# A change to a kernel

A Trainium2 kernel in Tile. Each change is traced through the code before it is run; then its result is given, and at the end why.

## The inputs

From the reference program:

~~~python
D_MODEL = 1024
BATCH = 1
SEQ = 1024
DEPTH = 2
CHUNK = 64
Q_BLOCK = 128
RMS_EPS = 1e-6
SUBLN_EPS = 1e-5
D_MIX = D_MODEL
D_FF = 4 * D_MODEL
DA_WIDTH = D_MIX // 4
DA_V = 64
DA_HEADS = DA_WIDTH // DA_V
DA_QK = DA_V // 2
MLA_WIDTH = D_MIX // 4
MLA_V = 64
MLA_HEADS = MLA_WIDTH // MLA_V
MLA_NOPE = 64
MLA_ROPE = 32
MLA_Q_LORA = D_MODEL // 4
MLA_KV_LORA = D_MODEL // 8
ROPE_THETA = 10000.0
SSM_WIDTH = D_MIX - DA_WIDTH - MLA_WIDTH
SSM_HEAD_DIM = 64
SSM_HEADS = SSM_WIDTH // SSM_HEAD_DIM
SSM_GROUPS = 2
SSM_STATE = 64
CONV_WIDTH = 4
CONV_CH = SSM_WIDTH + 2 * SSM_GROUPS * SSM_STATE
IN_SIZES = (DA_WIDTH, DA_WIDTH, DA_WIDTH, MLA_Q_LORA, MLA_KV_LORA, MLA_ROPE, SSM_WIDTH, CONV_CH, SSM_HEADS)
D_IN = sum(IN_SIZES)
kernel_name = 'hybrid_chunk_causal_parallel_heads'
~~~

The reference program's inputs, by name, type and shape:

~~~text
x: float32 [1, 1024, 1024]
c: float32 [1, 1024]
positions: int32 [1, 1024]
w_ada: float32 [2, 1024, 6144]
b_ada: float32 [2, 6144]
norm_g: float32 [2, 4, 1024]
w_in: float32 [2, 1024, 2472]
diff_lambda: float32 [2, 4, 32]
diff_subln_g: float32 [2, 64]
mla_q_norm_g: float32 [2, 256]
w_uq: float32 [2, 256, 384]
mla_kv_norm_g: float32 [2, 128]
w_ukv: float32 [2, 128, 512]
conv_w: float32 [2, 4, 768]
conv_b: float32 [2, 768]
dt_bias: float32 [2, 8]
a_log: float32 [2, 8]
d_skip: float32 [2, 8]
ssm_norm_g: float32 [2, 512]
w_out: float32 [2, 1024, 1024]
w_up: float32 [2, 1024, 4096]
w_down: float32 [2, 4096, 1024]
~~~

## The kernel

This version passes the check below. Parts that the changes do not touch are left out, as marked.

~~~python
import math
from contextlib import ExitStack, contextmanager
import numpy as np
import concourse.bass as bass
import concourse.tile as tile
from concourse import mybir
from concourse.masks import make_identity
F32 = mybir.dt.float32
F32R = mybir.dt.float32r
I32 = mybir.dt.int32
AF = mybir.ActivationFunctionType
ALU = mybir.AluOpType
AX = mybir.AxisListType
P = 128
T = 1024
NT = T // P
D = 1024
KD = D // P
DEPTH = 2
FF = 4096
D_IN = 2472
RMS_EPS = 1e-6
SUBLN_EPS = 1e-5
UPFRONT, UPPLUS = 8, 0
LC = 2
GROUPS = [4] + [2] * 12 + [4]
C_Q, C_K, C_V, C_CQ, C_CKV, C_KR, C_Z, C_XBC, C_DT = 0, 256, 512, 768, 1024, 1152, 1184, 1696, 2464
SLOT = 2048
R_WORDS = 9 * SLOT + 2 * 8 * 1024
F_WORDS = 14848
INV_FREQ = [float(v) for v in (
    np.float32(1) / (np.float32(10000) ** (np.arange(0, 32, 2).astype(np.float32) / np.float32(32)))
).astype(np.float32)]
class Arena:
    def __init__(self, t, words):
        self.t, self.words = t, words
        self.free = [(0, words)]
        self.ptr = 0
        self.live = {}
    def _take(self, n, top):
        if top:
            for i in range(len(self.free) - 1, -1, -1):
                a, m = self.free[i]
                if m >= n:
                    self._cut(i, a + m - n, n)
# ... lines 46 to 49 left out
        for i in order:
            a, m = self.free[i]
            lo = max(a, self.ptr) if a + m - max(a, self.ptr) >= n else a
            if m >= n:
                self._cut(i, lo, n)
# ... lines 55 to 57 left out
    def _cut(self, i, lo, n):
        a, m = self.free.pop(i)
        parts = []
        if lo > a:
            parts.append((a, lo - a))
        if a + m > lo + n:
            parts.append((lo + n, a + m - lo - n))
        self.free[i:i] = parts
    def get(self, *shape, top=False):
        n = 1
        for s in shape:
            n *= s
        m = (n + 31) // 32 * 32
        lo = self._take(m, top)
        if lo is None:
            raise MemoryError(f"arena: {n} words of {self.free}, live {sorted(self.live.values())}")
        ap = self.t[:, lo:lo + n]
        if len(shape) == 2:
            ap = ap.rearrange("p (a b) -> p a b", b=shape[1])
        elif len(shape) == 3:
            ap = ap.rearrange("p (a b c) -> p a b c", b=shape[1], c=shape[2])
        elif len(shape) == 4:
            ap = ap.rearrange("p (a b c d) -> p a b c d", b=shape[1], c=shape[2], d=shape[3])
        self.live[id(ap)] = (lo, m, ap)
        return ap
    def put(self, *aps):
        for ap in aps:
            lo, m, _ = self.live.pop(id(ap))
            self.free.append((lo, m))
        self.free.sort()
        out = []
        for a, m in self.free:
            if out and out[-1][0] + out[-1][1] == a:
                out[-1] = (out[-1][0], out[-1][1] + m)
            else:
                out.append((a, m))
        self.free = out
def f32(ap):
    return ap.bitcast(F32)
def bcast(ap, n):
    return ap.unsqueeze(len(ap.shape)).to_broadcast(list(ap.shape) + [n])
class Net:
    def __init__(self, ctx, tc, ins):
# ... lines 101 to 103 left out
        pool = lambda name, bufs, **k: ctx.enter_context(tc.tile_pool(name=name, bufs=bufs, **k))
        self.const = pool("const", 1)
        self.small = pool("small", 4)
        self.psum2 = pool("psum2", 2, space=bass.MemoryType.PSUM)
        self.psum = None
        self.dram = pool("dram", 1, space=bass.MemoryType.DRAM)
        self.R = self.const.tile([P, R_WORDS], F32R, name="split")
        self.turn = {}
        self.F = Arena(self.const.tile([P, F_WORDS], F32, name="arena_f"), F_WORDS)
        self.ident = self.const.tile([P, P], F32, name="ident")
        make_identity(nc, self.ident)
    def bank(self, tag="b"):
        if tag not in self.banks:
            tag = "b"
        return self.psum.tile([P, 512], F32, tag=tag, name=f"bank_{tag}", bufs=self.banks[tag])
    @contextmanager
    def phase(self, **banks):
        with self.tc.tile_pool(name="psum", bufs=1, space=bass.MemoryType.PSUM, reuse_waits="tile") as self.psum:
            self.banks = banks
            yield
        self.psum = None
    def bank2(self):
        return self.psum2.tile([P, 1024], F32, tag="s", name="bank_s")
    def slot(self, i, *shape, off=0):
        n = math.prod(shape)
        ap = self.R[:, i * SLOT + off:i * SLOT + off + n]
        if len(shape) == 2:
            ap = ap.rearrange("p (a b) -> p a b", b=shape[1])
        elif len(shape) == 3:
            ap = ap.rearrange("p (a b c) -> p a b c", b=shape[1], c=shape[2])
        return ap
    def ring(self, name, slots, *shape):
        n = self.turn[name] = (self.turn.get(name, -1) + 1) % len(slots)
        i = slots[n]
        return self.slot(int(i), *shape, off=int((i % 1) * SLOT))
    def sm(self, n, tag, dt=F32):
        return self.small.tile([P, n], dt, tag=f"{tag}_{n}", name=f"{tag}_{n}")
    def rsqrt(self, ssq, n, scale, eps):
        nc = self.nc
        m = self.sm(n, "rs_m")
        nc.vector.tensor_scalar(m, ssq, scale, eps, op0=ALU.mult, op1=ALU.add)
        y = self.sm(n, "rs_y")
        nc.vector.tensor_scalar(y.bitcast(I32), m.bitcast(I32), -0.5, 1597463007.0, op0=ALU.mult, op1=ALU.add)
        nc.vector.tensor_scalar(m, m, -0.5, None, op0=ALU.mult)
        t = self.sm(n, "rs_t")
        for _ in range(3):
            if n == 1:
                nc.vector.scalar_tensor_tensor(t, in0=y, scalar=m, in1=y, op0=ALU.mult, op1=ALU.mult)
            else:
                nc.vector.tensor_mul(t, y, y)
                nc.vector.tensor_mul(t, t, m)
            nc.vector.scalar_tensor_tensor(y, in0=t, scalar=1.5, in1=y, op0=ALU.add, op1=ALU.mult)
        return y
    def rstd(self, ssq, y=None):
        nc = self.nc
        y, m, t = self.sm(1, "rstd_y") if y is None else y, self.sm(1, "rstd_m"), self.sm(1, "rstd_t")
        nc.scalar.activation(y, ssq, AF.Sqrt, bias=self.eps, scale=1.0 / D)
        nc.vector.tensor_scalar(m, ssq, -0.5 / D, -0.5 * RMS_EPS, op0=ALU.mult, op1=ALU.add)
        nc.vector.reciprocal(y, y)
        nc.vector.scalar_tensor_tensor(t, in0=y, scalar=m, in1=y, op0=ALU.mult, op1=ALU.mult)
        nc.vector.scalar_tensor_tensor(y, in0=t, scalar=1.5, in1=y, op0=ALU.add, op1=ALU.mult)
        return y
    def mm3(self, out, wh, wl, xh, xl, start, stop):
        mm = self.nc.tensor.matmul
        mm(out, wh, xh, start=start, stop=False)
        mm(out, wh, xl, start=False, stop=False)
        mm(out, wl, xh, start=False, stop=stop)
    def mlp(self, l, hT, y, bg, finish):
        nc, F = self.nc, self.F
# ... lines 173 to 176 left out
        def load_up(f):
            st = F.get(KD, P)
            nc.sync.dma_start(st, w_up[:, :, f * P:(f + 1) * P])
            i = free.pop(0)
            wu = self.slot(i, 2, KD, P)
            nc.scalar.copy(wu[:, 0], st)
            nc.vector.tensor_sub(wu[:, 1], st, f32(wu[:, 0]))
            F.put(st)
            return i, wu
        def up(wu, r, hf):
            sl = slice(hf * 512, hf * 512 + 512)
            ps = self.bank()
            for k in range(KD):
                self.mm3(ps, wu[:, 0, k], wu[:, 1, k], hh[:, k, sl], hl[:, k, sl], k == 0, k == KD - 1)
            t = F.get(512)
            nc.scalar.activation(t, ps, AF.Relu)
            nc.scalar.activation(r[:, 0, sl], t, AF.Square)
            nc.gpsimd.tensor_mul(t, t, t)
            nc.vector.tensor_sub(r[:, 1, sl], t, f32(r[:, 0, sl]))
            F.put(t)
        def load_down(f):
            st = F.get(D)
            nc.sync.dma_start(st, w_dn[f * P:(f + 1) * P, :])
            i = free.pop(0)
            wd = self.slot(i, 2, D)
            nc.scalar.copy(wd[:, 0], st)
            nc.vector.tensor_sub(wd[:, 1], st, f32(wd[:, 0]))
            F.put(st)
            return i, wd
        f0 = 0
        for g, size in enumerate(GROUPS):
# ... lines 208 to 211 left out
            if g == 0:
                wus = [load_up(f) for f in fs]
                rs = [(i, self.slot(i, 2, T)) for i in (free.pop(0) for _ in fs)]
                for hf in range(2):
                    for (_, wu), (_, r) in zip(wus, rs):
                        up(wu, r, hf)
                free.extend(i for i, _ in wus)
                rw = [(r, load_down(f)) for f, r in zip(fs, rs)]
                next(bg, None)
            else:
                for f in fs:
                    i, wu = load_up(f)
                    r = free.pop(0)
                    r = (r, self.slot(r, 2, T))
                    for hf in range(2):
                        up(wu, r[1], hf)
                    free.append(i)
                    rw.append((r, load_down(f)))
                    next(bg, None)
            for t in range(NT):
                tok = slice(t * P, t * P + P)
# ... lines 233 to 237 left out
                if g == 0:
                    nc.scalar.copy(y[:, t], ps)
                else:
                    nc.vector.tensor_add(y[:, t], y[:, t], ps)
                if last:
# ... lines 243 to 245 left out
    def setup(self):
        nc, C, F = self.nc, self.const, self.F
        self.tri = C.tile([P, P], F32, name="tri")
# ... lines 249 to 251 left out
        self.mask = C.tile([P, P], F32, name="mask")
        nc.vector.tensor_scalar(self.mask, self.tri, -1.0, 1.0e30, op0=ALU.add, op1=ALU.mult)
        m = F.get(192)
        nc.gpsimd.memset(m, 0.0)
        nc.gpsimd.memset(m[0:1, 0:64], -1.0e30)
        nc.gpsimd.memset(m[0:1, 128:192], 1.0)
        self.chunk = C.tile([P, 192], F32R, name="chunk_mask")
        nc.vector.tensor_copy(self.chunk, m)
        F.put(m)
        self.eps = C.tile([P, 1], F32, name="eps")
        nc.gpsimd.memset(self.eps, RMS_EPS)
        self.ones = C.tile([P, P], F32, name="ones")
        nc.gpsimd.memset(self.ones, 1.0)
        c8 = F.get(8)
        nc.sync.dma_start(c8, self.i["c"].rearrange("o (p k) -> (o p) k", k=8))
        e8 = F.get(8)
        nc.scalar.activation(e8, c8, AF.Exp, scale=-1.0)
        nc.vector.tensor_scalar(e8, e8, 1.0, None, op0=ALU.add)
        nc.vector.reciprocal(e8, e8)
        self.cond = C.tile([P, 8], F32, name="cond")
        nc.vector.tensor_mul(self.cond, c8, e8)
        F.put(c8, e8)
        self.cz = [C.tile([P, 2, P], F32, name=f"cz{n}") for n in range(2)]
        for b in self.cz:
            nc.gpsimd.memset(b, 0.0)
        self.binit = [C.tile([P, 256], F32, name=f"binit{n}") for n in range(2)]
        for b in self.binit:
            nc.gpsimd.memset(b, 0.0)
        dt = lambda name, shape, d=F32: self.dram.tile(shape, d, name=name)
        self.d_mod = dt("d_mod", [DEPTH, 6, D])
        self.d_x = [dt(f"d_x{n}", [T, D]) for n in range(2 * DEPTH - 1)]
        self.d_qk = [dt(f"d_qk{l}", [4, 2 * P, 2, T], F32R) for l in range(DEPTH)]
        self.d_xbc = [dt(f"d_xbc{l}", [6, P, T]) for l in range(DEPTH)]
        self.d_acs = [dt(f"d_acs{l}", [64, P]) for l in range(DEPTH)]
        self.d_c = [dt(f"d_c{l}", [T, 416]) for l in range(DEPTH)]
        self.d_cc = [dt(f"d_cc{l}", [T, D]) for l in range(DEPTH)]
    def rope_tables(self):
        nc, F = self.nc, self.F
        pi_ = self.small.tile([8, P], I32, tag="pos_i", name="pos_i", bufs=1)
        nc.sync.dma_start(pi_, self.i["positions"].rearrange("o (t p) -> (o t) p", p=P))
        pf = self.small.tile([8, P], F32, tag="pos_f", name="pos_f", bufs=1)
        nc.vector.tensor_copy(pf, pi_)
        ps = self.bank()
        nc.tensor.transpose(ps[:, 0:8], pf, self.ident[0:8, 0:8])
        pos = F.get(8)
        nc.vector.tensor_copy(pos, ps[:, 0:8])
        inv = F.get(16)
        for n, v in enumerate(INV_FREQ):
            nc.gpsimd.memset(inv[:, n:n + 1], v)
        a, n_ = F.get(8, 16), F.get(8, 16)
        nc.vector.tensor_mul(a, bcast(pos, 16), inv.unsqueeze(1).to_broadcast([P, 8, 16]))
        two_pi = 2.0 * math.pi
        parts, rest = [], two_pi
        for _ in range(3):
            q = 2.0 ** (math.floor(math.log2(rest)) - 7)
            v = math.floor(rest / q) * q
            parts.append(v)
            rest -= v
        parts.append(float(np.float32(rest)))
        magic = 12582912.0
        for mult in (4096.0, 1.0):
            nc.vector.tensor_scalar(n_, a, 1.0 / (two_pi * mult), magic, op0=ALU.mult, op1=ALU.add)
            nc.vector.tensor_scalar(n_, n_, -magic, None, op0=ALU.add)
            for v in parts:
                nc.vector.scalar_tensor_tensor(a, in0=n_, scalar=-v * mult, in1=a, op0=ALU.mult, op1=ALU.add)
        nc.vector.tensor_scalar(a, a, 3.1415925, -3.1415925, op0=ALU.min, op1=ALU.max)
        self.rcos = self.const.tile([P, 8, 2, 16], F32, name="rcos")
        self.rsin = self.const.tile([P, 8, 2, 16], F32, name="rsin")
        nc.scalar.activation(n_, a, AF.Sin, scale=0.5)
        nc.vector.tensor_mul(n_, n_, n_)
        nc.vector.tensor_scalar(self.rcos[:, :, 0, :], n_, -2.0, 1.0, op0=ALU.mult, op1=ALU.add)
        nc.vector.tensor_copy(self.rcos[:, :, 1, :], self.rcos[:, :, 0, :])
        nc.scalar.activation(self.rsin[:, :, 1, :], a, AF.Sin)
        nc.vector.tensor_scalar(self.rsin[:, :, 0, :], self.rsin[:, :, 1, :], -1.0, None, op0=ALU.mult)
        F.put(pos, inv, a, n_)
    def params(self, l):
        nc, I, F = self.nc, self.i, self.F
        p = {}
        rows = F.get(P)
        dma = nc.sync.dma_start
        dma(rows[0:24], I["conv_w"][l].rearrange("w (m c) -> (w m) c", c=P))
        dma(rows[24:30], I["conv_b"][l:l + 1].rearrange("o (m c) -> (o m) c", c=P))
        dma(rows[30:34], I["ssm_norm_g"][l:l + 1].rearrange("o (m c) -> (o m) c", c=P))
        dma(rows[34:36], I["mla_q_norm_g"][l:l + 1].rearrange("o (m c) -> (o m) c", c=P))
        dma(rows[36:37], I["mla_kv_norm_g"][l:l + 1])
        dma(rows[37:38, 0:64], I["diff_subln_g"][l:l + 1])
        dma(rows[37:38, 64:128], I["diff_subln_g"][l:l + 1])
        ps = self.bank()
        nc.tensor.transpose(ps[:, 0:38], rows[0:38], self.ident[0:38, 0:38])
        cols = self.const.tile([P, 38], F32, name=f"cols{l}")
        nc.vector.tensor_copy(cols, ps[:, 0:38])
        F.put(rows)
        lam0 = 0.8 - 0.6 * math.exp(-0.3 * l)
        nc.vector.tensor_scalar(cols[:, 0:30], cols[:, 0:30], 0.5, None, op0=ALU.mult)
        nc.vector.tensor_scalar(cols[:, 34:36], cols[:, 34:36], 96.0 ** -0.5, None, op0=ALU.mult)
        nc.vector.tensor_scalar(cols[:, 37:38], cols[:, 37:38], 1.0 - lam0, None, op0=ALU.mult)
        p["tap"] = lambda w, m: cols[:, w * 6 + m:w * 6 + m + 1]
        p["cb"] = lambda m: cols[:, 24 + m:25 + m]
        p["uq"] = [cols[:, 34:35], cols[:, 35:36]]
        p["ukv"] = cols[:, 36:37]
        p["out"] = [cols[:, 37:38]] * 2 + [None] * 2 + [cols[:, 30 + n:31 + n] for n in range(4)]
        h8 = self.const.tile([P, 24], F32, name=f"h8_{l}")
        for n, k in enumerate(("dt_bias", "a_log", "d_skip")):
            dma(h8[:, n * 8:n * 8 + 8], I[k][l:l + 1].to_broadcast([P, 8]))
        p["dtb"], p["a"], p["dsk"] = h8[:, 0:8], h8[:, 8:16], h8[:, 16:24]
        nc.scalar.activation(p["a"], p["a"], AF.Exp)
        lp = F.get(P)
        dma(lp, I["diff_lambda"][l:l + 1].rearrange("o a b -> o (a b)").to_broadcast([P, P]))
        l4 = lp.rearrange("p (x y d) -> p x y d", x=2, y=2)
        pr = F.get(2, 32)
        nc.vector.tensor_mul(pr, l4[:, :, 0, :], l4[:, :, 1, :])
        s2 = self.sm(2, "lam2")
        nc.vector.tensor_reduce(s2, pr, axis=AX.X, op=ALU.add)
        nc.scalar.activation(s2, s2, AF.Exp)
        nlam = self.const.tile([P, 1], F32, name=f"nlam{l}")
        nc.vector.scalar_tensor_tensor(nlam, in0=s2[:, 1:2], scalar=-lam0, in1=s2[:, 0:1], op0=ALU.add, op1=ALU.subtract)
        F.put(lp, pr)
        p["nlam"] = nlam
        return p
    def mod_chunk(self, l, sec, q, dst=None, W=256, on_pe=False):
        nc, F = self.nc, self.F
        c0 = sec * D + q * W
        w = F.get(8, W)
        nc.sync.dma_start(w, self.i["w_ada"][l].rearrange("(p k) n -> p k n", k=8)[:, :, c0:c0 + W])
        self.nmod = getattr(self, "nmod", -1) + 1
        b = self.binit[self.nmod % 2][:, 0:W]
        nc.sync.dma_start(b[0:1], self.i["b_ada"][l:l + 1, c0:c0 + W])
        acc = F.get(W)
        if on_pe:
            ps = self.bank("b")[:, 0:W]
            for k in range(8):
                nc.tensor.matmul(ps, self.cond[:, k:k + 1].to_broadcast([P, P]), w[:, k], start=k == 0, stop=False)
            nc.tensor.matmul(ps, self.ones, b, start=False, stop=True)
            F.put(w)
            yield
        else:
            for k in range(8):
                nc.vector.scalar_tensor_tensor(acc, in0=w[:, k], scalar=self.cond[:, k:k + 1], in1=b if k == 0 else acc,
                                               op0=ALU.mult, op1=ALU.add)
            F.put(w)
            yield
            ps = self.bank("t")[:, 0:W]
            nc.tensor.matmul(ps, self.ones, acc, start=True, stop=True)
        n = P if dst is not None else 1
        o = (dst if dst is not None else acc)[0:n]
        if sec in (0, 3):
            nc.scalar.copy(o, ps[0:n])
        else:
            g = F.get(W)
            row = {1: 0, 2: 1, 4: 2, 5: 3}[sec]
            src = self.i["norm_g"][l, row:row + 1, q * W:q * W + W]
            nc.sync.dma_start(g[0:n], src.to_broadcast([n, W]))
            if sec in (1, 4):
                nc.vector.scalar_tensor_tensor(o, in0=ps[0:n], scalar=1.0, in1=g[0:n], op0=ALU.add, op1=ALU.mult)
            else:
                nc.vector.tensor_mul(o, ps[0:n], g[0:n])
            F.put(g)
        if dst is None:
            nc.sync.dma_start(self.d_mod[l, sec:sec + 1, q * W:q * W + W], o)
        F.put(acc)
    def mod_stream(self, todo, per, lag=1):
        held = []
        for n, a in enumerate(todo):
            c = self.mod_chunk(*a)
            next(c)
            held.append(c)
            if len(held) > lag:
                next(held.pop(0), None)
            if n % per == per - 1:
                yield
        for c in held:
            next(c, None)
    @staticmethod
    def mod_rows(l, secs, W):
        return [(l, s, q, None, W) for s in secs for q in range(D // W)]
    def mod_load(self, l, sec, top=False):
        t = self.F.get(D, top=top)
        self.nc.sync.dma_start(t, self.d_mod[l, sec:sec + 1].to_broadcast([P, D]))
        return t
    def norm(self, x, a, b, xn):
        nc = self.nc
        ss = self.sm(1, "nss")
        nc.scalar.activation(xn, x, AF.Square, accum_out=ss)
        nc.vector.scalar_tensor_tensor(xn, in0=x, scalar=self.rstd(ss), in1=a, op0=ALU.mult, op1=ALU.mult)
        nc.gpsimd.tensor_add(xn, xn, b)
    def transp8(self, x, hi, lo, t, wide=False):
        nc = self.nc
        sl = slice(t * P, t * P + P)
        if wide:
            ps = self.bank2()
            for k in range(KD):
                nc.tensor.transpose(ps[:, k * P:k * P + P], x[:, k * P:k * P + P], self.ident)
            pv = ps.rearrange("p (k q) -> p k q", q=P)
            nc.scalar.copy(hi[:, :, sl], pv)
            nc.vector.tensor_sub(lo[:, :, sl], pv, f32(hi[:, :, sl]))
            return
        for k0 in (0, 4):
            ps = self.bank("t")
            for k in range(4):
                nc.tensor.transpose(ps[:, k * P:k * P + P], x[:, (k0 + k) * P:(k0 + k) * P + P], self.ident)
            pv = ps.rearrange("p (k q) -> p k q", q=P)
            nc.scalar.copy(hi[:, k0:k0 + 4, sl], pv)
            nc.vector.tensor_sub(lo[:, k0:k0 + 4, sl], pv, f32(hi[:, k0:k0 + 4, sl]))
    def get_hT(self):
        return self.slot(9, KD, T), self.slot(13, KD, T)
    def finish(self, y, src, g, dst, t, x, u, junk):
        nc = self.nc
        tok = slice(t * P, t * P + P)
        nc.sync.dma_start(x, src[tok])
        ss = self.sm(1, "fss")
        nc.scalar.activation(junk, y, AF.Square, accum_out=ss)
        nc.vector.scalar_tensor_tensor(u, in0=y, scalar=self.rstd(ss), in1=g, op0=ALU.mult, op1=ALU.mult)
        nc.gpsimd.tensor_add(x, x, u)
        nc.sync.dma_start(dst[tok], x)
    def load_w(self, w, cols, slot, eng=None):
        nc, F = self.nc, self.F
# ... lines 468 to 480 left out
        return wt
    def feat_major(self, wt, m, hT, hf):
        ps = self.bank()
        mm = slice(m * P, m * P + P)
        sl = slice(hf * 512, hf * 512 + 512)
        for k in range(KD):
            self.mm3(ps, wt[:, 0, k, mm], wt[:, 1, k, mm], hT[0][:, k, sl], hT[1][:, k, sl], k == 0, k == KD - 1)
        return ps
    def tok_major(self, wt, hT, t, n):
        ps = self.bank()[:, 0:n]
        sl = slice(t * P, t * P + P)
        for k in range(KD):
            self.mm3(ps, hT[0][:, k, sl], hT[1][:, k, sl], wt[:, 0, k], wt[:, 1, k], k == 0, k == KD - 1)
        return ps
    def in_proj(self, l, hT, st, bg, late):
        nc, F = self.nc, self.F
        w = self.i["w_in"][l]
        p = st["p"]
        pair = lambda m: [(C_Q + m * P, C_Q + m * P + P), (C_K + m * P, C_K + m * P + P)]
        run = lambda c, n=256: [(c, c + n)]
        chunks = [pair(0), run(C_V), run(C_CQ, 212), [(C_CQ + 212, C_Z), (C_DT, C_DT + 8)]]
        chunks += [run(C_XBC + c * 256) for c in range(3)] + [pair(1)] + [run(C_Z + c * 256) for c in range(2)]
        load = lambda c: self.load_w(w, chunks[c], 6 if c % 2 else 2, nc.gpsimd if c > 1 else nc.vector)
        wts = {0: load(0)}
        def ahead(c):
            if c + 1 < len(chunks):
                wts[c + 1] = load(c + 1)
            return wts.pop(c)
        def qk(m, wt, hf):
            for i in range(2):
                s = 32.0 ** -0.5 if i == 0 else 1.0
                ps = self.feat_major(wt, i, hT, hf)
                e = self.ring("pt", (8, 8.5), 2, 512)
                nc.scalar.activation(e[:, 0], ps, AF.Copy, scale=s)
                nc.vector.scalar_tensor_tensor(e[:, 1], in0=ps, scalar=s, in1=f32(e[:, 0]), op0=ALU.mult, op1=ALU.subtract)
                d = self.d_qk[l][:, m * P:m * P + P, i, hf * 512:hf * 512 + 512]
                d = d.rearrange("(h a) r c -> r h a c" if i == 0 else "(a h) r c -> r h a c", a=2)
                for a in range(2):
                    nc.gpsimd.dma_start(d[:, :, a], e)
                next(bg, None)
                yield 5.1
        wt = ahead(0)
        for hf in range(2):
            next(late, None)
            yield from qk(0, wt, hf)
        for _ in late:
            pass
        wt = ahead(1)
        for t in range(NT):
            ps = self.tok_major(wt, hT, t, 256)
            self.split_v(ps.rearrange("p (h e) -> p h e", e=64), st["vda"], t)
            if t % 2:
                next(bg, None)
                yield 5.1
        yield "attend"
        for c in range(2):
            wt = ahead(2 + c)
            for t in range(NT):
                ps = self.tok_major(wt, hT, t, 212)
                tok = slice(t * P, t * P + P)
                n = 212 - 8 * c
                e, j = F.get(212), F.get(212)
                nc.scalar.copy(e[:, 0:n], ps[:, 0:n])
                n0 = 44 if c else 212
                nc.scalar.activation(j[:, 0:n0], ps[:, 0:n0], AF.Square, accum_out=st["css"][:, c, t:t + 1])
                if c:
                    nc.vector.tensor_copy(st["dtr"][:, t], ps[:, 204:212])
                    nc.scalar.activation(j[:, 44:172], ps[:, 44:172], AF.Square, accum_out=st["css"][:, 2, t:t + 1])
                nc.sync.dma_start(self.d_c[l][tok, c * 212:c * 212 + n], e[:, 0:n])
                F.put(e, j)
                if t % 2:
                    next(bg, None)
                    yield 4.6
        first, scores, second, done = self.ssm(l, st)
        for c in range(3):
            wt = ahead(4 + c)
            for m2 in range(2):
                m = c * 2 + m2
                xr, acc = F.get(T + 4), F.get(T)
                nc.gpsimd.memset(xr[:, 0:4], 0.0)
                for hf in range(2):
                    ps = self.feat_major(wt, m2, hT, hf)
                    nc.scalar.copy(xr[:, 4 + hf * 512:516 + hf * 512], ps)
                    nc.scalar.activation(acc[:, hf * 512:hf * 512 + 512], ps, AF.Identity, bias=p["cb"](m), scale=p["tap"](3, m))
                    next(bg, None)
                    yield 5.1
                for j in range(3):
                    nc.vector.scalar_tensor_tensor(acc, in0=xr[:, 1 + j:1 + j + T], scalar=p["tap"](j, m), in1=acc,
                                                   op0=ALU.mult, op1=ALU.add)
                th = xr[:, 4:4 + T]
                nc.scalar.activation(th, acc, AF.Tanh)
                nc.vector.scalar_tensor_tensor(acc, in0=th, scalar=1.0, in1=acc, op0=ALU.add, op1=ALU.mult)
                nc.sync.dma_start(self.d_xbc[l][m], acc)
                F.put(xr, acc)
        wt = ahead(7)
        for hf in range(2):
            yield from qk(1, wt, hf)
        for _ in bg:
            pass
        yield "pairs"
        wz = [ahead(8), ahead(9)]
        held = first(0)
        yield 2.0
        for t in range(NT):
            ps = self.bank()
            tok = slice(t * P, t * P + P)
            for c in range(2):
                for k in range(KD):
                    self.mm3(ps[:, c * 256:c * 256 + 256], hT[0][:, k, tok], hT[1][:, k, tok], wz[c][:, 0, k], wz[c][:, 1, k],
                             k == 0, k == KD - 1)
            z = F.get(512)
            nc.scalar.activation(z, ps, AF.Tanh, scale=0.5)
            nc.vector.scalar_tensor_tensor(z, in0=z, scalar=1.0, in1=ps, op0=ALU.add, op1=ALU.mult)
            yield 5.1
            held = scores(t, held)
            yield 1.0
            new = first(t + 1) if t + 1 < NT else None
            yield 1.0
            if t + 1 == NT:
                yield "hidden"
            second(t, z, held)
            yield 5.0
            held = new
        done()
    def split_v(self, ps, v, t):
        self.nc.scalar.copy(v[:, :, t, 0:64], ps)
        self.nc.vector.tensor_sub(v[:, :, t, 64:128], ps, f32(v[:, :, t, 0:64]))
    def softmax(self, S, n, p, nm, ls):
        nc = self.nc
        nc.vector.tensor_reduce(nm, S[:, 0:n], axis=AX.X, op=ALU.max, negate=True)
        nc.scalar.activation(p[:, 0:n], S[:, 0:n], AF.Exp, bias=nm, accum_out=ls)
    def p_times_v(self, pa, pb, i, v, rl, out):
        nc, F = self.nc, self.F
        bk = self.bank("a")
        acc = bk[:, 0:256]
        for c in range(i + 1):
            last = c == i
            ps = self.bank("t")
            blocks = [(2 * c, pa), (2 * c, pb), (2 * c + 1, pb)] if last else \
                [(2 * c, pa), (2 * c, pb), (2 * c + 1, pa), (2 * c + 1, pb)]
            for n, (j, pt) in enumerate(blocks):
                nc.tensor.transpose(ps[:, n * P:n * P + P], pt[:, j * P:j * P + P], self.ident)
            w = len(blocks) * P
            e = self.ring("pt", (8, 8.5), 2, 512)
            nc.scalar.copy(e[:, 0, 0:w], ps[:, 0:w])
            nc.vector.tensor_sub(e[:, 1, 0:w], ps[:, 0:w], f32(e[:, 0, 0:w]))
            for jj in range(2):
                half = last and jj == 1
                for hl in range(2):
                    nc.tensor.matmul(acc[:, 128:256] if half else acc, v[:, 2 * c + jj],
                                     e[:, hl, 256:384] if half else e[:, hl, jj * 256:jj * 256 + 256],
                                     start=c == 0 and jj == 0 and hl == 0, stop=last and jj == 1 and hl == 1)
            if not last:
                yield
        o = F.get(256)
        nc.scalar.copy(o, acc)
        po = bk[:, 256:512]
        for t in range(2):
# ... lines 639 to 644 left out
    def da_head(self, l, h, st):
        nc, F = self.nc, self.F
        Q, K = [], []
# ... lines 648 to 654 left out
        rl = self.small.tile([P, 8, 2], F32, tag="da_rl", name="da_rl", bufs=2)
        v = st["vda"][:, h]
        def scores(i, pt):
            for t in (2 * i, 2 * i + 1):
# ... lines 659 to 661 left out
                for mp in range(2):
                    S = self.bank2()
# ... lines 664 to 696 left out
        held = iter(())
# ... lines 698 to 709 left out
    def lora(self, l, st):
        nc, F, I = self.nc, self.F, self.i
# ... lines 712 to 717 left out
        nc.scalar.activation(wukv, wukv, AF.Copy, scale=p["ukv"])
# ... lines 719 to 730 left out
        F.put(tmp, k0)
        def first(t):
            cn = F.get(384)
            nc.sync.dma_start(cn, self.d_c[l][t * P:t * P + P, 0:384])
            nc.vector.tensor_scalar(cn[:, 0:256], cn[:, 0:256], rq[:, t:t + 1], None, op0=ALU.mult)
            nc.vector.tensor_scalar(cn[:, 256:384], cn[:, 256:384], rkv[:, t:t + 1], None, op0=ALU.mult)
            ps = self.bank("t")[:, 0:384]
            for k in range(3):
                nc.tensor.transpose(ps[:, k * P:k * P + P], cn[:, k * P:k * P + P], self.ident)
            F.put(cn)
            cT = F.get(384)
            nc.scalar.copy(cT, ps)
            return cT
        def second(t, cT):
            pq = self.bank()[:, 0:384]
            for k in range(2):
# ... lines 747 to 768 left out
        def third(t, qk):
            tok = slice(t * P, t * P + P)
            for src, dst in zip(qk, (st["QT"][:, :, :, t % 2 * P:t % 2 * P + P], st["KT"][:, :, :, tok])):
                pt = self.bank("t")
                for h in range(4):
                    nc.tensor.transpose(pt[0:96, h * P:h * P + P], src[:, h], self.ident)
                pv = pt[0:96].rearrange("p (h q) -> p h q", q=P)
                nc.scalar.copy(dst[0:96, :, 0], pv)
                nc.vector.tensor_sub(dst[0:96, :, 1], pv, f32(dst[0:96, :, 0]))
                F.put(src)
        return first, second, third, lambda: F.put(kr, wuq, wukv)
    def mla(self, l, st, cc):
        nc, F = self.nc, self.F
        first, second, third, done = self.lora(l, st)
        a, b = {}, {}
        def scores(h, i, pt):
            QT, KT = st["QT"][:, h], st["KT"][:, h]
            ll, rl = self.sm(2, "ml_l"), self.sm(2, "ml_rl")
            for tt in range(2):
                n = P * (2 * i + tt + 1)
                tok = slice(tt * P, tt * P + P)
                S = self.bank2()
# ... lines 791 to 801 left out
        def values(h, i, pt):
            rl = pt.pop()
            yield from self.p_times_v(pt[0], pt[1], i, st["vml"][:, h], rl, cc[i][:, :, 256 + h * 64:320 + h * 64])
            F.put(*pt)
        def ahead(n, i):
            t = 2 * i
            if n == 0:
                a[t] = first(t)
            elif n == 1:
                a[t + 1] = first(t + 1)
                b[t] = second(t, a.pop(t))
            elif n == 2:
                b[t + 1] = second(t + 1, a.pop(t + 1))
        for n in range(3):
            ahead(n, 0)
            yield 2.0
        held, last = iter(()), None
        for i in range(4):
            for t in (2 * i, 2 * i + 1):
                third(t, b.pop(t))
                yield 2.0
                next(held, None)
            cc[i] = F.get(2, D, top=True)
            rows = self.d_cc[l][i * 256:i * 256 + 256].rearrange("(t p) e -> p t e", p=P)
            nc.sync.dma_start(cc[i][:, :, 0:256], rows[:, :, 0:256])
            nc.sync.dma_start(cc[i][:, :, 512:1024], rows[:, :, 512:1024])
            for h in range(4):
                pt = []
                for _ in scores(h, i, pt):
                    yield 2.0 + 2 * i
                    next(held, None)
                for _ in held:
                    yield 1.0
# ... lines 835 to 840 left out
            last = i
        done()
        for _ in held:
            yield 1.0
        yield last
    def ssm(self, l, st):
        nc, F = self.nc, self.F
        p = st["p"]
        v, u, z, s = (F.get(8, 8) for _ in range(4))
        nc.vector.tensor_tensor(v, st["dtr"], p["dtb"].unsqueeze(1).to_broadcast([P, 8, 8]), op=ALU.add)
        nc.vector.scalar_tensor_tensor(u, in0=v, scalar=-1.0, in1=v, op0=ALU.mult, op1=ALU.max)
        nc.scalar.activation(u, u, AF.Exp, scale=-1.0)
        nc.vector.tensor_scalar(z, u, 2.0, None, op0=ALU.add)
        nc.vector.reciprocal(z, z)
        nc.vector.tensor_mul(u, u, z)
        nc.vector.tensor_mul(z, u, u)
        nc.vector.tensor_scalar(s, z, 2.0 / 17, 2.0 / 15, op0=ALU.mult, op1=ALU.add)
        for c in (13, 11, 9, 7, 5, 3, 1):
            nc.vector.tensor_mul(s, s, z)
            nc.vector.tensor_scalar(s, s, 2.0 / c, None, op0=ALU.add)
        nc.vector.tensor_mul(s, s, u)
        dt = v
        nc.vector.scalar_tensor_tensor(dt, in0=v, scalar=0.0, in1=s, op0=ALU.max, op1=ALU.add)
        F.put(z, s)
        dA = u
        nc.vector.scalar_tensor_tensor(dA, in0=dt, scalar=-1.0, in1=p["a"].unsqueeze(1).to_broadcast([P, 8, 8]),
                                       op0=ALU.mult, op1=ALU.mult)
        ps = self.bank()
        dA2 = dA.rearrange("p t h -> p (t h)")
        nc.tensor.matmul(ps[:, 0:64], self.tri, dA2, start=True, stop=True)
        nc.tensor.matmul(ps[:, 64:128], self.ones, dA2, start=True, stop=True)
        nacs, de, ea, dec = (F.get(8, 8) for _ in range(4))
        fl = lambda a: a.rearrange("p t h -> p (t h)")
        nc.vector.tensor_scalar(fl(nacs), ps[:, 0:64], -1.0, None, op0=ALU.mult)
        nc.scalar.activation(fl(ea), ps[:, 0:64], AF.Exp)
        nc.vector.tensor_add(fl(de), ps[:, 64:128], fl(nacs))
        nc.scalar.activation(fl(de), fl(de), AF.Exp)
        nc.scalar.activation(fl(dec), ps[:, 64:128], AF.Exp)
        state = F.get(8, 64, top=True)
        nc.gpsimd.memset(state, 0.0)
        F.put(u)
        pt = self.bank("t")[0:64, 0:P]
        nc.tensor.transpose(pt, fl(nacs), self.ident)
        at = F.get(P)
        nc.vector.tensor_scalar(at[0:64], pt, -1.0, None, op0=ALU.mult)
        nc.sync.dma_start(self.d_acs[l], at[0:64])
        F.put(at)
        def first(t):
            tok = slice(t * P, t * P + P)
            xT, cT = F.get(5, P), self.cz[t % 2]
            L = F.get(8, P)
            rows = self.d_acs[l][t * 8:t * 8 + 8].rearrange("(o h) c -> o (h c)", o=1)
            nc.sync.dma_start(L.rearrange("p h c -> p (h c)"), rows.to_broadcast([P, 8 * P]))
            nc.sync.dma_start(xT, self.d_xbc[l][0:5, :, tok].rearrange("m p c -> p m c"))
            for g in range(2):
                nc.sync.dma_start(cT[g * 64:g * 64 + 64, g], self.d_xbc[l][5, g * 64:g * 64 + 64, tok])
            nc.gpsimd.tensor_add(L, L, self.mask.unsqueeze(1).to_broadcast([P, 8, P]))
            for h in range(8):
                nc.scalar.activation(L[:, h], L[:, h], AF.Exp, bias=nacs[:, t, h:h + 1])
            xd, y, xs = F.get(8, 64), F.get(8, 64), F.get(8, 64)
            ps = self.bank("t")
            for k in range(4):
                nc.tensor.transpose(ps[:, k * P:k * P + P], xT[:, k], self.ident)
            nc.scalar.copy(xs.rearrange("p h e -> p (h e)"), ps)
            nc.gpsimd.tensor_mul(xd, xs, bcast(dt[:, t], 64))
            nc.gpsimd.tensor_mul(y, xs, bcast(p["dsk"], 64))
            F.put(xs)
            return xT, xd, y, L
        def scores(t, tiles):
            xT, xd, y, L = tiles
            bt = F.get(P)
            G = self.bank()
            nc.tensor.matmul(G[:, 0:256], xT[:, 4], self.cz[t % 2], start=True, stop=True)
            nc.tensor.transpose(G[:, 256:384], xT[:, 4], self.ident)
            L4 = L.rearrange("p (g h) c -> p g h c", g=2)
            nc.vector.tensor_mul(L4, L4, G[:, 0:256].rearrange("p (g c) -> p g c", g=2).unsqueeze(2).to_broadcast([P, 2, 4, P]))
            nc.scalar.copy(bt, G[:, 256:384])
            F.put(xT)
            return bt, xd, y, L
        def second(t, zt, tiles):
            bt, xd, y, L = tiles
            tok = slice(t * P, t * P + P)
            yd = self.bank()
            for h in range(8):
                nc.tensor.matmul(yd[:, h * 64:h * 64 + 64], L[:, h], xd[:, h], start=True, stop=True)
            nc.vector.tensor_add(y, y, yd.rearrange("p (h e) -> p h e", e=64))
            if t < NT - 1:
                nc.gpsimd.tensor_mul(xd, xd, bcast(de[:, t], 64))
            if t > 0:
                xs = F.get(8, 64)
                yo = self.bank()
                for g in range(2):
                    nc.tensor.matmul(yo[:, g * 256:g * 256 + 256], self.cz[t % 2][:, g],
                                     state[:, g * 4:g * 4 + 4].rearrange("p h e -> p (h e)"), start=True, stop=True)
                nc.vector.tensor_mul(xs, yo.rearrange("p (h e) -> p h e", e=64), bcast(ea[:, t], 64))
                nc.gpsimd.tensor_add(y, y, xs)
                F.put(xs)
            if t < NT - 1:
                if t > 0:
                    nc.gpsimd.tensor_mul(state, state, bcast(dec[:, t], 64))
                sp = self.bank()
                nc.tensor.matmul(sp, bt, xd.rearrange("p h e -> p (h e)"), start=True, stop=True)
                nc.vector.tensor_add(state, state, sp.rearrange("p (h e) -> p h e", e=64))
            yf = y.rearrange("p h e -> p (h e)")
            nc.vector.scalar_tensor_tensor(yf, in0=yf, scalar=0.5, in1=zt, op0=ALU.mult, op1=ALU.mult)
            for g in range(2):
                nc.scalar.activation(zt[:, 0:256], yf[:, g * 256:g * 256 + 256], AF.Square, accum_out=st["yss"][:, t, g:g + 1])
            nc.sync.dma_start(self.d_cc[l][tok, 512:1024], yf)
            F.put(zt, *tiles)
        return first, scores, second, lambda: F.put(v, nacs, de, ea, dec, state)
    def load_wout(self, l, st, n):
        nc, F = self.nc, self.F
        for k in range(len(st["wo"]), len(st["wo"]) + n):
            s = F.get(D)
            nc.sync.dma_start(s, self.i["w_out"][l, k * P:k * P + P])
            wt = self.slot(k, 2, D)
            gn = st["p"]["out"][k]
            if gn is None:
                nc.scalar.copy(wt[:, 0], s)
                nc.vector.tensor_sub(wt[:, 1], s, f32(wt[:, 0]))
            else:
                nc.scalar.activation(wt[:, 0], s, AF.Copy, scale=gn)
                nc.vector.scalar_tensor_tensor(wt[:, 1], in0=s, scalar=gn, in1=f32(wt[:, 0]), op0=ALU.mult, op1=ALU.subtract)
            F.put(s)
            st["wo"].append(wt)
    def out_proj(self, l, t, st, cc, src, dst, g, cT):
        nc, F = self.nc, self.F
# ... lines 968 to 975 left out
        u = F.get(D)
        ss = self.sm(2, "fss")
        for dh in range(2):
            dd = slice(dh * 512, dh * 512 + 512)
            y = self.bank()
            for k in range(KD):
                self.mm3(y, cT[0][:, k], cT[1][:, k], wo[k][:, 0, dd], wo[k][:, 1, dd], k == 0, k == KD - 1)
                if k % 2:
                    yield 1.3
            nc.scalar.activation(u[:, dd], y, AF.Square, accum_out=ss[:, dh:dh + 1])
            nc.scalar.copy(u[:, dd], y)
        x = F.get(D)
        nc.sync.dma_start(x, src[t * P:t * P + P])
        s = self.sm(1, "fs1")
        nc.vector.tensor_add(s, ss[:, 0:1], ss[:, 1:2])
        rs = self.rsqrt(s, 1, 1.0 / D, RMS_EPS)
# ... lines 992 to 995 left out
    def renorm(self, t, src, nxt, hT):
        F = self.F
        x, u = F.get(D), F.get(D)
        self.nc.sync.dma_start(x, src[t * P:t * P + P])
        self.norm(x, *nxt, u)
        F.put(x)
        yield 1.0
        self.transp8(u, hT[0], hT[1], t, True)
        F.put(u)
        yield 1.0
    def mixer(self, l, hT, st, bg, late, src, dst):
        nc, F = self.nc, self.F
        ip = self.in_proj(l, hT, st, bg, late)
        da = self.attention([self.da_head(l, h, st) for h in range(4)])
        self.drain(self.until(ip, "attend"))
        next(da)
        self.weave((80, self.until(da, 2)), (125, self.until(ip, "pairs")))
        self.weave((80, da), (90, self.until(ip, "hidden")))
# ... lines 1014 to 1032 left out
    def until(gen, mark):
        for c in gen:
            if c is mark or (type(c) is int and c == mark):
                return
            yield c
    @staticmethod
    def drain(gen):
        for _ in gen:
            pass
    @staticmethod
    def weave(*streams):
        todo = [[0.0, n, g] for n, g in streams]
        while todo:
            todo.sort(key=lambda s: s[0])
            s = todo[0]
            try:
                c = next(s[2])
                s[0] += c / s[1] if type(c) is float else 0.0
            except StopIteration:
                todo.remove(s)
    @staticmethod
    def chain(*gens):
        for g in gens:
            yield from g
    def run(self, out, dump=None):
        nc, F, I = self.nc, self.F, self.i
# ... lines 1059 to 1094 left out
            def finish(t, slot):
                if t == 0:
                    tail["g"] = self.mod_load(l, 5)
                    tail["x"] = [F.get(D) for _ in range(3)]
                    tail["nxt"] = (self.mod_load(l + 1, 1), self.mod_load(l + 1, 0)) if l + 1 < DEPTH else None
                if tail["nxt"] and t > 0:
                    self.norm(tail["x"][(t - 1) % 3], *tail["nxt"], y[:, t - 1])
                if t < NT:
                    self.finish(y[:, t], self.d_x[2 * l], tail["g"], o, t, tail["x"][t % 3], y[:, t],
                                self.slot(slot, D, off=D * (t % 2)))
# ... lines 1105 to 1113 left out
                def late_norm(y=y):
                    for t in range(NT):
                        self.transp8(y[:, t], hT[0], hT[1], t, True)
                        if t % 4 == 3:
                            yield
                    F.put(y)
# ... lines 1120 to 1123 left out
_INS = ["x", "c", "positions", "w_ada", "b_ada", "norm_g", "w_in", "diff_lambda", "diff_subln_g", "mla_q_norm_g", "w_uq",
        "mla_kv_norm_g", "w_ukv", "conv_w", "conv_b", "dt_bias", "a_log", "d_skip", "ssm_norm_g", "w_out", "w_up", "w_down"]
def build(tc, ins, out):
    with ExitStack() as ctx:
        Net(ctx, tc, ins).run(out)
def kernel(**inputs):
# ... lines 1130 to 1133 left out
    for name in _INS:
        a = np.ascontiguousarray(inputs[name])
        arrays[f"in_{name}"] = a
        aps[name] = nc.dram_tensor(f"in_{name}", a.shape, mybir.dt.from_np(a.dtype), kind="ExternalInput").ap()
    out = nc.dram_tensor("out_x", (1, T, D), F32, kind="ExternalOutput").ap()
# ... lines 1139 to 1143 left out
~~~

## The check

Each version is built for the chip and then run in the instruction-level simulator with its race detector on. The run must end, and the outputs must be finite and agree with the reference within bounds. A version can fail by a data race, a semaphore race, a deadlock, NaN or inf, wrong values, a read of memory that it has not written, or a refusal by the build. The simulator fills memory that was never written with NaN and refuses most reads of bytes that still belong to an earlier tile. Tile gives a tile its slot at its first write; tiles of one tag take their slots in the order in which the code first writes them, while other ready work may be reordered; a deadlock over slots is found when the kernel is built. The race detector takes semaphore waits and drains, with what follows from them, as order. Queue order serves between TensorE's matmuls and transposes, except in the row-tile case below; on another engine it does not order a compute instruction's write after an earlier compute instruction's read, whatever the distance. It also counts as data races, when nothing orders them, two engines on one PSUM bank and 32-partition quadrant, reads included; two matmuls from different row tiles of one tiling mode into one bank and quadrant; and two Pool instructions in which different Q7 cores both read or both write the same 16 partitions, the cores being counted from each operand's start partition. A wait on an engine's compute instruction covers its earlier compute instructions. Most reads of SBUF or PSUM bytes last written under another tensor's name are refused, padding included.

## Change 1, to the kernel above

~~~diff
--- before.py
+++ after.py
@@ -27,7 +27,7 @@
 C_Q, C_K, C_V, C_CQ, C_CKV, C_KR, C_Z, C_XBC, C_DT = 0, 256, 512, 768, 1024, 1152, 1184, 1696, 2464
 SLOT = 2048
 R_WORDS = 9 * SLOT + 2 * 8 * 1024
-F_WORDS = 14848
+F_WORDS = 15680
 INV_FREQ = [float(v) for v in (
     np.float32(1) / (np.float32(10000) ** (np.arange(0, 32, 2).astype(np.float32) / np.float32(32)))
 ).astype(np.float32)]
@@ -140,12 +140,11 @@
         return self.small.tile([P, n], dt, tag=f"{tag}_{n}", name=f"{tag}_{n}")
     def rsqrt(self, ssq, n, scale, eps):
         nc = self.nc
-        m = self.sm(n, "rs_m")
+        m, t = (self.small.tile([P, 16], F32, tag=f"rs_{c}", name=f"rs_{c}", bufs=3)[:, 0:n] for c in "mt")
+        y = self.sm(n, "rs_y")
         nc.vector.tensor_scalar(m, ssq, scale, eps, op0=ALU.mult, op1=ALU.add)
-        y = self.sm(n, "rs_y")
         nc.vector.tensor_scalar(y.bitcast(I32), m.bitcast(I32), -0.5, 1597463007.0, op0=ALU.mult, op1=ALU.add)
         nc.vector.tensor_scalar(m, m, -0.5, None, op0=ALU.mult)
-        t = self.sm(n, "rs_t")
         for _ in range(3):
             if n == 1:
                 nc.vector.scalar_tensor_tensor(t, in0=y, scalar=m, in1=y, op0=ALU.mult, op1=ALU.mult)
@@ -274,9 +273,6 @@
         self.cz = [C.tile([P, 2, P], F32, name=f"cz{n}") for n in range(2)]
         for b in self.cz:
             nc.gpsimd.memset(b, 0.0)
-        self.binit = [C.tile([P, 256], F32, name=f"binit{n}") for n in range(2)]
-        for b in self.binit:
-            nc.gpsimd.memset(b, 0.0)
         dt = lambda name, shape, d=F32: self.dram.tile(shape, d, name=name)
         self.d_mod = dt("d_mod", [DEPTH, 6, D])
         self.d_x = [dt(f"d_x{n}", [T, D]) for n in range(2 * DEPTH - 1)]
@@ -287,12 +283,12 @@
         self.d_cc = [dt(f"d_cc{l}", [T, D]) for l in range(DEPTH)]
     def rope_tables(self):
         nc, F = self.nc, self.F
-        pi_ = self.small.tile([8, P], I32, tag="pos_i", name="pos_i", bufs=1)
+        pf, pi = F.get(P), F.get(P)
+        pi_ = pi[0:8].bitcast(I32)
         nc.sync.dma_start(pi_, self.i["positions"].rearrange("o (t p) -> (o t) p", p=P))
-        pf = self.small.tile([8, P], F32, tag="pos_f", name="pos_f", bufs=1)
-        nc.vector.tensor_copy(pf, pi_)
+        nc.vector.tensor_copy(pf[0:8], pi_)
         ps = self.bank()
-        nc.tensor.transpose(ps[:, 0:8], pf, self.ident[0:8, 0:8])
+        nc.tensor.transpose(ps[:, 0:8], pf[0:8], self.ident[0:8, 0:8])
         pos = F.get(8)
         nc.vector.tensor_copy(pos, ps[:, 0:8])
         inv = F.get(16)
@@ -323,7 +319,7 @@
         nc.vector.tensor_copy(self.rcos[:, :, 1, :], self.rcos[:, :, 0, :])
         nc.scalar.activation(self.rsin[:, :, 1, :], a, AF.Sin)
         nc.vector.tensor_scalar(self.rsin[:, :, 0, :], self.rsin[:, :, 1, :], -1.0, None, op0=ALU.mult)
-        F.put(pos, inv, a, n_)
+        F.put(pos, inv, a, n_, pf, pi)
     def params(self, l):
         nc, I, F = self.nc, self.i, self.F
         p = {}
@@ -373,8 +369,8 @@
         c0 = sec * D + q * W
         w = F.get(8, W)
         nc.sync.dma_start(w, self.i["w_ada"][l].rearrange("(p k) n -> p k n", k=8)[:, :, c0:c0 + W])
-        self.nmod = getattr(self, "nmod", -1) + 1
-        b = self.binit[self.nmod % 2][:, 0:W]
+        b = F.get(W)
+        nc.gpsimd.memset(b, 0.0)
         nc.sync.dma_start(b[0:1], self.i["b_ada"][l:l + 1, c0:c0 + W])
         acc = F.get(W)
         if on_pe:
@@ -382,13 +378,13 @@
             for k in range(8):
                 nc.tensor.matmul(ps, self.cond[:, k:k + 1].to_broadcast([P, P]), w[:, k], start=k == 0, stop=False)
             nc.tensor.matmul(ps, self.ones, b, start=False, stop=True)
-            F.put(w)
+            F.put(w, b)
             yield
         else:
             for k in range(8):
                 nc.vector.scalar_tensor_tensor(acc, in0=w[:, k], scalar=self.cond[:, k:k + 1], in1=b if k == 0 else acc,
                                                op0=ALU.mult, op1=ALU.add)
-            F.put(w)
+            F.put(w, b)
             yield
             ps = self.bank("t")[:, 0:W]
             nc.tensor.matmul(ps, self.ones, acc, start=True, stop=True)
@@ -551,27 +547,37 @@
                 if t % 2:
                     next(bg, None)
                     yield 4.6
-        first, scores, second, done = self.ssm(l, st)
+        ssm = self.ssm(l, st)
+        next(ssm)
         for c in range(3):
             wt = ahead(4 + c)
             for m2 in range(2):
                 m = c * 2 + m2
-                xr, acc = F.get(T + 4), F.get(T)
-                nc.gpsimd.memset(xr[:, 0:4], 0.0)
+                prev = None
                 for hf in range(2):
                     ps = self.feat_major(wt, m2, hT, hf)
-                    nc.scalar.copy(xr[:, 4 + hf * 512:516 + hf * 512], ps)
-                    nc.scalar.activation(acc[:, hf * 512:hf * 512 + 512], ps, AF.Identity, bias=p["cb"](m), scale=p["tap"](3, m))
+                    xr, acc = F.get(516), F.get(512)
+                    nc.scalar.copy(xr[:, 4:516], ps)
+                    if hf == 0:
+                        nc.gpsimd.memset(xr[:, 0:4], 0.0)
+                    else:
+                        nc.gpsimd.tensor_copy(xr[:, 0:4], prev[:, 512:516])
+                        F.put(prev)
+                    nc.scalar.activation(acc, ps, AF.Identity, bias=p["cb"](m), scale=p["tap"](3, m))
                     next(bg, None)
                     yield 5.1
-                for j in range(3):
-                    nc.vector.scalar_tensor_tensor(acc, in0=xr[:, 1 + j:1 + j + T], scalar=p["tap"](j, m), in1=acc,
-                                                   op0=ALU.mult, op1=ALU.add)
-                th = xr[:, 4:4 + T]
-                nc.scalar.activation(th, acc, AF.Tanh)
-                nc.vector.scalar_tensor_tensor(acc, in0=th, scalar=1.0, in1=acc, op0=ALU.add, op1=ALU.mult)
-                nc.sync.dma_start(self.d_xbc[l][m], acc)
-                F.put(xr, acc)
+                    for j in range(3):
+                        nc.vector.scalar_tensor_tensor(acc, in0=xr[:, 1 + j:513 + j], scalar=p["tap"](j, m), in1=acc,
+                                                       op0=ALU.mult, op1=ALU.add)
+                    th = F.get(512)
+                    nc.scalar.activation(th, acc, AF.Tanh)
+                    nc.vector.scalar_tensor_tensor(acc, in0=th, scalar=1.0, in1=acc, op0=ALU.add, op1=ALU.mult)
+                    nc.sync.dma_start(self.d_xbc[l][m, :, hf * 512:hf * 512 + 512], acc)
+                    F.put(th, acc)
+                    prev = xr
+                F.put(prev)
+            if c == 0:
+                first, scores, second, done = next(ssm)
         wt = ahead(7)
         for hf in range(2):
             yield from qk(1, wt, hf)
@@ -865,7 +871,8 @@
         dA = u
         nc.vector.scalar_tensor_tensor(dA, in0=dt, scalar=-1.0, in1=p["a"].unsqueeze(1).to_broadcast([P, 8, 8]),
                                        op0=ALU.mult, op1=ALU.mult)
-        ps = self.bank()
+        yield
+        ps = self.bank("t")
         dA2 = dA.rearrange("p t h -> p (t h)")
         nc.tensor.matmul(ps[:, 0:64], self.tri, dA2, start=True, stop=True)
         nc.tensor.matmul(ps[:, 64:128], self.ones, dA2, start=True, stop=True)
@@ -947,7 +954,7 @@
                 nc.scalar.activation(zt[:, 0:256], yf[:, g * 256:g * 256 + 256], AF.Square, accum_out=st["yss"][:, t, g:g + 1])
             nc.sync.dma_start(self.d_cc[l][tok, 512:1024], yf)
             F.put(zt, *tiles)
-        return first, scores, second, lambda: F.put(v, nacs, de, ea, dec, state)
+        yield first, scores, second, lambda: F.put(v, nacs, de, ea, dec, state)
     def load_wout(self, l, st, n):
         nc, F = self.nc, self.F
         for k in range(len(st["wo"]), len(st["wo"]) + n):
~~~

### Trace

1. The hunks in order.
 - `F_WORDS` goes from 14848 to 15680.
 - `rsqrt`: `m` and `t` become `[:, 0:n]` slices of [P, 16] tiles, tags `rs_m` and `rs_t`, bufs=3. `y` keeps its tag.
 - `setup`: `self.binit` (two [P, 256] tiles) is removed.
 - `rope_tables`: `pi_` and `pf` move from `small` to the arena.
 - `mod_chunk`: `b` becomes `F.get(W)`, memset by Pool, and is freed with `w`.
 - `in_proj`: `ssm` is driven as a generator, and the convolution runs in two 512-column halves with a 4-column carry.
 - `ssm`: a bare `yield` precedes the cumulative matmuls, `ps` takes tag `"t"`, and `return` becomes `yield`.

2. SBUF space. Growth is 832 * 4 = 3328 bytes per partition. Removed are `binit` 2 * 1024 = 2048, and `pos_i` and `pos_f` 512 each = 1024. That leaves +256. In `rsqrt` the new tags cost 2 * 3 * 64 = 384. The old ones cost 2 * 4 * 32 = 256 for n=1, another 256 for any other n up to 8, and 512 for n=16. With n=1 and n=8 the net is +128; with n=16 as well it is -384. The visible large parts are R 34816 * 4 = 139264 and F 62720, together 201984 of about 212,800, leaving about 10,800. The printed const tiles are ident, tri, mask and ones 2048, chunk 768, eps and cond 64, cz 2048, rcos and rsin 2048, cols 320, h8 192, nlam 64: 7552. That leaves about 3,300 for `small` and unseen tiles. The full total cannot be formed from the printed lines, but the exchange is close to neutral.

3. `rsqrt` width. Can n exceed 16? The printed call is `self.rsqrt(s, 1, 1.0 / D, RMS_EPS)`. The others are in omitted lines. The printed statistics are per token tile: `css[:, c, t:t + 1]` gives 8 columns per section, and `yss[:, t, g:g + 1]` gives 8 * 2 = 16. No printed line needs more than 16.

4. `rsqrt` contents and slots. `m[:, 0:n]` is wholly written by the first `tensor_scalar` before its bitcast read, and `t` is written by `scalar_tensor_tensor` or `tensor_mul` before it is read. Columns n to 15 are never read. For n=1, `scalar=m` is still a [P, 1] operand. The fourth call reuses an earlier call's slot; that call's last accesses to `m` and `t` precede in program order and depend on nothing later. Neither escapes the function, so a rotation of 3 cannot form a cycle.

5. `rope_tables`. `pi[0:8].bitcast(I32)` is [8, 128], matching the DMA source of 1024 positions as 8 rows. The DMA writes those rows, Vector converts them into `pf[0:8]`, and the transpose reads only `pf[0:8]` with an 8 by 8 identity. Partitions 8 to 127 are not read. `F.put(..., pf, pi)` passes the original objects, so `id(ap)` finds them; the bitcast slice has another name. `math.pi` is called qualified, so the local `pi` does no harm.

6. `mod_chunk`. Do stale words remain in rows 1 to 127 of `b`? `nc.gpsimd.memset(b, 0.0)` clears all 128 rows, then the DMA fills row 0. The DMA overlaps the memset in row 0, so the tracked write-after-write dependency orders it. On the PE path the last matmul sums one bias row and 127 zero rows. On the Vector path k=0 reads `b` and gives `acc`. Both reads are written before `F.put(w, b)`, so a later owner of the words takes a tracked dependency on them. `b` dies before the yield, so concurrent held chunks carry only `acc`; the transient rise is 256 words for W=256, against 832 added.

7. Convolution, first half. `xr` is 516 words (544 taken), `acc` 512. The copy writes 4..515 and the memset 0..3, so all is written. Tap j reads `xr[:, 1+j:513+j]`: j=0 is 1..512, j=2 is 3..514, inside 516. Column 4+k holds x[k], so tap 0 sees x[k-3], as before.

8. Second half. `prev[:, 512:516]` holds x[508..511], copied into columns 0..3. Output 512 with j=0 reads column 1, which is x[509] = x[512-3]. Correct. Was `prev` spoiled by the Tanh? Formerly `th` was `xr[:, 4:4 + T]`; now `th = F.get(512)` is separate, so `prev` stays intact across the yield. The Pool copy is SBUF to SBUF over 128 partitions from partition 0, with each Q7 core on its own 16, so it is legal and free of cross-core overlap.

9. Frees and PSUM. In half 1, `prev` (half 0) is freed after the copy; after it, `prev = xr` and the final `F.put(prev)` frees half 1. `th` and `acc` are freed per half. Nothing leaks or is freed twice. Peak is 544 + 544 + 512 = 1600 before the put, and 544 + 512 + 512 = 1568 after, below the old 1056 + 1024 = 2080. Both reads of `ps` come before the yield; the taps read only `xr` and `acc`.

10. Stores. `self.d_xbc[l][m, :, hf * 512:hf * 512 + 512]` is [128, 512], the shape of `acc`. Over m 0..5 and hf 0..1 the twelve stores cover [6, 128, 1024], and `first(t)` reads them only after all of them.

11. `ssm` as a generator. The first `next` runs through `dA`, with `v` and `u` live. The second, at c=0 after both m2, runs on to the tuple. `first, scores, second, done` are first used after "pairs", later than that. The inner functions hold no yield, so they remain ordinary calls. `dtr` is fully written in the preceding c=0..1 token loop. After the first yield `u` is still owned, so `dA2` reads its own values.

12. Tag `"t"` in `ssm`. Can `ps` and `pt` deadlock if there is one buffer? `ps` is read by nacs, ea, de and dec; all are written before the transpose into `pt`, and none waits for `pt`. No yield lies between. The printed users of `"t"` in `p_times_v`, `third`, `first` and `mod_chunk` also finish their reads before yielding. One tensor per bank leaves the two `start=True` matmuls in disjoint, completed groups, so cleared bits harm nothing, in line with the Trainium skill's PSUM page.

13. Arena fragmentation. `state` is taken from the top later than before, while attention holds its own pieces. `attention`, `_take` and `da_head` are partly omitted, so the fit cannot be counted. Convolution pieces are smaller and the arena is larger, which both favour fitting.

14. Weighing. No data, ordering or indexing fault is found. The riskiest new access is the carry read of `prev` across the yield, closed by `th = F.get(512)` with `F.put(prev)` only after the copy. The remaining doubt is space, in the arena or in SBUF, which the printed lines do not show failing. The forecast is a pass.

Verdict before the run: it passes the check (chance of passing: 83 in 100).

### Result

The version passed the check.

## Why change 1 passed

A near version deadlocked:

~~~text
DeadlockException: Deadlock detected!
Tile rs_y_4928 (needed by I-4931, InstTensorScalarPtr from kernel.py::145) is waiting for a slot of tag 'rs_y' (without tag= or offset=, a tile's tag is its name) of pool 'small' (bufs=3); all of that tag's slots are held by rs_y_4310, rs_y_4325, rs_y_4671.
Tile bank_a_5019 (needed by I-5027, InstMatmult from kernel.py::635) is waiting for a slot of tag 'a' of pool 'psum' (bufs=1); all of that tag's slots are held by bank_a_4955.
Tile bank_s_5169 (needed by I-5170, InstMatmult from kernel.py::166) is waiting for a slot of tag 's' of pool 'psum2' (bufs=2); all of that tag's slots are held by bank_s_5070, bank_s_5148.
[cut]
~~~

From that version to this one:

~~~diff
--- before.py
+++ after.py
@@ -28,5 +28,5 @@
 SLOT = 2048
 R_WORDS = 9 * SLOT + 2 * 8 * 1024
-F_WORDS = 15744
+F_WORDS = 15680
 INV_FREQ = [float(v) for v in (
     np.float32(1) / (np.float32(10000) ** (np.arange(0, 32, 2).astype(np.float32) / np.float32(32)))
@@ -141,5 +141,6 @@
     def rsqrt(self, ssq, n, scale, eps):
         nc = self.nc
-        m, y, t = (self.small.tile([P, 16], F32, tag=f"rs_{c}", name=f"rs_{c}", bufs=3)[:, 0:n] for c in "myt")
+        m, t = (self.small.tile([P, 16], F32, tag=f"rs_{c}", name=f"rs_{c}", bufs=3)[:, 0:n] for c in "mt")
+        y = self.sm(n, "rs_y")
         nc.vector.tensor_scalar(m, ssq, scale, eps, op0=ALU.mult, op1=ALU.add)
         nc.vector.tensor_scalar(y.bitcast(I32), m.bitcast(I32), -0.5, 1597463007.0, op0=ALU.mult, op1=ALU.add)
~~~

The easiest place to break is the lifetime of what `rsqrt` returns. `m` and `t` are scratch: their last use is inside the function, so with three shared slots per tag, `rs_m` and `rs_t`, no caller's read of `m` or `t` holds a slot. `y` leaves through `return y` and keeps its slot until the caller's last read.

The line that keeps this right is `y = self.sm(n, "rs_y")`. It makes the tag `rs_y_{n}`, so each width has its own slots, four of them from `self.small = pool("small", 4)`, as in the passing kernel.

The near version put `y` with the scratch: `for c in "myt"` with `bufs=3`, one tag for every width. Its message shows `rs_y_4928` waiting while `rs_y_4310`, `rs_y_4325` and `rs_y_4671` hold all three slots of `rs_y`. The waiting `InstTensorScalarPtr` is likely the first write of `y`. The waits on `bank_a_5019` and `bank_s_5169` are likely links of the same cycle, with the end cut. Which callers hold the three results is not printed.

The rule comes from the message: a tile waits for a slot while all slots of its tag are held. The convolution carry and the generator form of `ssm` are also sound in the printed lines.

On a chip. No chip run of this version is shown, and a pass in the simulator leaves that open.

The trace in hindsight. Step 4 came closest: `m` and `t` do not escape, so a rotation of three is safe. Step 1 only notes that `y` keeps its tag; no step says that `y` does escape and that its per-width slots therefore matter. Step 14 put the main risk on the carry instead.

Step 2's net figures hold for the whole change: 256 + 384 - (256 + 256) = +128 with n=1 and n=8, and 256 + 384 - (256 + 256 + 512) = -384 with n=16 as well. No step of the trace is found false.

Steps 3 and 13 rested on left-out lines, and step 13's fit was a guess. The pass settles the widths, the arena fit and the SBUF space for this build.

To carry over. When tiles of several widths are merged under one tag with fewer slots, separate scratch that dies inside the helper from the tile it returns, and count how many returned tiles callers hold at once.
